# A change to a kernel

A Trainium2 kernel in Tile. Each change is traced through the code before it is run; then its result is given, and at the end why.

## The inputs

From the reference program:

~~~python
D_MODEL = 1024
BATCH = 1
SEQ = 1024
DEPTH = 1
HEAD_DIM = 64
NSA_HEADS = 8
NSA_KV = 2
NSA_REP = NSA_HEADS // NSA_KV
RWKV_HEADS = 8
NSA_WIDTH = NSA_HEADS * HEAD_DIM
RWKV_WIDTH = RWKV_HEADS * HEAD_DIM
MIX_WIDTH = NSA_WIDTH + RWKV_WIDTH
KV_WIDTH = NSA_KV * HEAD_DIM
ROPE_DIM = HEAD_DIM // 4
ROPE_THETA = 500000.0
CMP_BLOCK = 32
CMP_STRIDE = 16
CMP_HIDDEN = 256
SEL_BLOCK = 64
SEL_TOPK = 8
WINDOW = 512
Q_BLOCK = 128
DECAY_RANK = 64
ICLR_RANK = 64
RWKV_SHIFT_WIDTH = 3 * RWKV_WIDTH + DECAY_RANK + ICLR_RANK
IN_SIZES = (NSA_WIDTH, KV_WIDTH, KV_WIDTH, KV_WIDTH, KV_WIDTH, KV_WIDTH, KV_WIDTH,
            3 * NSA_HEADS, NSA_WIDTH, RWKV_SHIFT_WIDTH, RWKV_WIDTH)
IN_WIDTH = sum(IN_SIZES)
SCALE = HEAD_DIM ** -0.5
RMS_EPS = 1e-6
GN_EPS = 64e-5
NEG_INF = -1e30
FORCE_BONUS = 1e3
kernel_name = "hymba_nsa_rwkv7_hybrid"
_drawn_inputs = setup_inputs
def setup_inputs(seed: int = 0) -> dict:
    key = jax.random.key(seed)
    ks = jax.random.split(key, 24)
    f32 = jnp.float32
    def nrm(k, shape, scale):
        return jax.random.normal(k, shape, f32) * scale
    L = DEPTH
    return {
        "x": nrm(ks[0], (BATCH, SEQ, D_MODEL), 1.0),
        "norm_g": 1.0 + nrm(ks[1], (L, D_MODEL), 0.05),
        "w_in": nrm(ks[2], (L, D_MODEL, IN_WIDTH), D_MODEL ** -0.5),
        "cmp_pos_k": nrm(ks[3], (L, CMP_BLOCK, HEAD_DIM), 0.1),
        "cmp_w1_k": nrm(ks[4], (L, CMP_BLOCK * HEAD_DIM, CMP_HIDDEN), (CMP_BLOCK * HEAD_DIM) ** -0.5),
        "cmp_w2_k": nrm(ks[5], (L, CMP_HIDDEN, HEAD_DIM), CMP_HIDDEN ** -0.5),
        "cmp_pos_v": nrm(ks[6], (L, CMP_BLOCK, HEAD_DIM), 0.1),
        "cmp_w1_v": nrm(ks[7], (L, CMP_BLOCK * HEAD_DIM, CMP_HIDDEN), (CMP_BLOCK * HEAD_DIM) ** -0.5),
        "cmp_w2_v": nrm(ks[8], (L, CMP_HIDDEN, HEAD_DIM), CMP_HIDDEN ** -0.5),
        "shift_mu": jax.random.uniform(ks[9], (L, RWKV_SHIFT_WIDTH), f32),
        "decay_w0": jax.random.uniform(ks[10], (L, RWKV_WIDTH), f32, -4.0, 1.0),
        "decay_up": nrm(ks[11], (L, DECAY_RANK, RWKV_WIDTH), 0.1 * DECAY_RANK ** -0.5),
        "iclr_a0": nrm(ks[12], (L, RWKV_WIDTH), 0.5),
        "iclr_up": nrm(ks[13], (L, ICLR_RANK, RWKV_WIDTH), 0.5 * ICLR_RANK ** -0.5),
        "k_k": 0.85 + nrm(ks[14], (L, RWKV_WIDTH), 0.05),
        "k_a": 1.0 + nrm(ks[15], (L, RWKV_WIDTH), 0.05),
        "r_k": nrm(ks[16], (L, RWKV_WIDTH), 0.1),
        "gn_w": 1.0 + nrm(ks[17], (L, RWKV_WIDTH), 0.05),
        "gn_b": nrm(ks[18], (L, RWKV_WIDTH), 0.02),
        "w_out": nrm(ks[19], (L, MIX_WIDTH, D_MODEL), MIX_WIDTH ** -0.5),
        "final_g": 1.0 + nrm(ks[20], (D_MODEL,), 0.05),
    }
def setup_inputs(seed=0):
    import zlib
    import numpy as np
    out = dict(_drawn_inputs(seed))
    spreads = {}
    factors = {'cmp_pos_k': 8.0,
     'cmp_w1_k': 3.713,
     'cmp_w2_k': 3.753,
     'cmp_pos_v': 6.011,
     'decay_up': 8.0,
     'k_k': 6.378,
     'k_a': 2.952,
     'gn_w': 3.099,
     'gn_b': 7.681}
    for name, (base, spread) in spreads.items():
        noise = np.random.default_rng([zlib.crc32(name.encode()), seed]).standard_normal(out[name].shape)
        drawn = base * np.exp(spread * noise) if base else spread * noise
        out[name] = __import__('jax').numpy.asarray(drawn.astype(out[name].dtype))
    for name, factor in factors.items():
        out[name] = (out[name] * factor).astype(out[name].dtype)
    return out
~~~

## The kernel

This version passes the check below. Parts that the changes do not touch are left out, as marked.

~~~python
import math
from contextlib import ExitStack
import numpy as np
import concourse.bass as bass
import concourse.tile as tile
from concourse import mybir
from concourse.masks import make_identity
FT = mybir.dt.float32
FR = mybir.dt.float32r
BF = mybir.dt.bfloat16
I32 = mybir.dt.int32
AF = mybir.ActivationFunctionType
OP = mybir.AluOpType
# ... lines 14 to 16 left out
S = 1024
D = 1024
# ... lines 19 to 23 left out
def shape_constants():
# ... lines 25 to 28 left out
    inv = f32(500000.0) ** (-np.arange(half, dtype=f32) / f32(half))
# ... lines 30 to 63 left out
def trunk_kernel(ctx, tc, x, norm_g, w_in, cmp_pos_k, cmp_w1_k, cmp_w2_k, cmp_pos_v, cmp_w1_v,
# ... lines 65 to 67 left out
    V, A, G, T = nc.vector, nc.scalar, nc.gpsimd, nc.tensor
    def plain(a):
        return a.bitcast(FT) if a.dtype == FR else a
    def dma(o, i):
        return nc.sync.dma_start(plain(o), plain(i))
# ... lines 73 to 75 left out
    def pool(stack, name, side=None, space=None, bufs=1):
        kw = dict(name=name, bufs=bufs, reuse_waits="tile")
# ... lines 78 to 81 left out
        return stack.enter_context(tc.tile_pool(**kw))
    const = ctx.enter_context(tc.tile_pool(name="const", bufs=1, side="left"))
    small = ctx.enter_context(tc.tile_pool(name="small", bufs=2, side="left"))
    dram = ctx.enter_context(tc.tile_pool(name="dram", bufs=1, space=DRAM))
    proj_stack, start_stack, rwkv_stack, elem_stack = (ExitStack() for _ in range(4))
    pj = pool(proj_stack, "pj", "left")
# ... lines 88 to 90 left out
    def st(dt=FT, name="st"):
        return pj.tile([128, 512], dt, tag="st", name=name, bufs=3)
    def mm(o, l, r, start=True, stop=True):
        return T.matmul(o, l, r, start=start, stop=stop)
# ... lines 95 to 155 left out
        V.tensor_scalar(ii, v.bitcast(I32), 1, None, op0=OP.arith_shift_right)
# ... lines 157 to 173 left out
    dQ = dram.tile([512, S], FT, name="dQ")
    dU = dram.tile([128, 3, 512], FR, name="dU")
    dG = dram.tile([2, 40, S], FR, name="dG")
    dQH = dram.tile([512, S], FR, name="dQH")
    dQL = dram.tile([512, S], FR, name="dQL")
    dKH = [dram.tile([128, S], FR, name=f"dKH{b}") for b in range(2)]
    dKL = [dram.tile([128, S], FR, name=f"dKL{b}") for b in range(2)]
    dKC = [dram.tile([128, S], FT, name=f"dKC{b}") for b in range(2)]
    dKF = [dram.tile([128, S], FT, name=f"dKF{b}") for b in range(2)]
# ... lines 183 to 190 left out
    wv = w_in.rearrange("l (k p) c -> p (l k) c", p=128)
    gt = const.tile([128, 8, 24], FT, name="gt")
    def start_stage():
        sp = pool(start_stack, "start", "right")
# ... lines 195 to 201 left out
        wh, wl = [], []
        raws = []
        for q in range(4):
            dma(xts[q + 1], xr[q + 1])
            raw = sp.tile([128, 2, 280], FT, name=f"vr{q}")
# ... lines 207 to 215 left out
        for raw in raws:
# ... lines 217 to 223 left out
        for t in range(8):
            xt = xts[t]
# ... lines 226 to 241 left out
            pv = p.rearrange("p (k t) -> p k t", t=128)
            A.activation(hh[half][:, :, o], pv, AF.Copy)
            V.tensor_tensor(hl[half][:, :, o], pv, hh[half][:, :, o].bitcast(FT), op=OP.subtract)
        for t in range(8):
            half, o = t // 4, slice((t % 4) * 128, (t % 4) * 128 + 128)
            if t == 5:
                prepare_constants(prow)
                G.tensor_copy(pair01, pair)
            p = psJ("pv")
            for k in range(8):
                a, b = hh[half][:, k, o], hl[half][:, k, o]
                mm(p[:, :280], a, wh[k], start=(k == 0), stop=False)
                mm(p[:, :280], b, wh[k], start=False, stop=False)
                mm(p[:, :280], a, wl[k], start=False, stop=(k == 7))
            vs_ = st()
            A.activation(vs_[:, 0:256], p[:, 0:256], AF.Copy)
# ... lines 258 to 260 left out
        V.tensor_scalar(gt, gt, 0.5, 0.5, op0=OP.mult, op1=OP.add)
        up = sp.tile([128, 3, 512], FR, name="up")
        for i in range(2):
            A.activation(up[:, i, :], ups[i], AF.Copy)
            r = slice(i * 64, i * 64 + 64)
            G.tensor_tensor(up[r, 2, :], ups[i][r], up[r, i, :].bitcast(FT), op=OP.subtract)
        dma(dU, up)
        ar_ = sp.tile([40, 2, S], FT, name="augr")
        dma(ar_, aug.rearrange("b p t -> p b t"))
# ... lines 270 to 320 stand in the diff
        def through(self, name):
            last = [g.name for g in self.groups].index(name)
            while self.at < last or (self.at == last and self.gen is not None):
                self.step(1)
    def shifted(i, outs):
        last = []
        def use(p, half):
            mt = pj.tile([128, 513], FT, tag="mt", name="mt", bufs=1)
            if half == 0:
                G.memset(mt[:, 0:1], 0.0)
            else:
                G.tensor_copy(mt[:, 0:1], last[0])
            A.activation(mt[:, 1:513], p, AF.Copy, scale=mu(i))
            if half == 0:
                last.append(small.tile([128, 1], FT, tag="last", name="last"))
                G.tensor_copy(last[0], mt[:, 512:513])
            V.scalar_tensor_tensor(outs[half], p, omm(i), mt[:, 0:512], op0=OP.mult, op1=OP.add)
        return use
    wS = pj.tile([128, S], FR, name="wS")
    aS = pj.tile([128, S], FR, name="aS")
    up_f = {}
    state = [None]
    HP = [slice(0, 64), slice(64, 128)]
    OP_ = [slice(64, 128), slice(0, 64)]
    def r2(name, bufs, shape=(128, 512), dt=FT):
        return rw.tile(list(shape), dt, tag=name, name=name, bufs=bufs)
    def e2(name, bufs, shape=(128, 512)):
        return re.tile(list(shape), FT, tag=name, name=name, bufs=bufs)
    def s2t():
        return e2("s2", 5)
    def psb1(tag, bufs=1):
        return lambda name: rps.tile([128, 512], FT, tag=tag, name=name, bufs=bufs)
    psE, psB, psN, psC, psY = psb1("E"), psb1("B", 2), psb1("N"), psb1("C"), psb1("Y")
    def v3(t, n=64):
        return t.rearrange("p (c t) -> p c t", t=n)
    FI = (slice(0, 256), slice(256, 512))
    def wkv_load(n):
        fp, qd = n // 4, n % 4
        ts_ = slice(qd * 256, qd * 256 + 256)
        rkv = [e2("mix" + "rkv"[i], 2) for i in range(3)]
        for i in range(3):
            dma(rkv[i].rearrange("p (f t) -> p f t", f=2),
                dM[i].rearrange("f p t -> p f t")[:, 2 * fp:2 * fp + 2, ts_])
        if qd == 0:
            up_f[fp] = rw.tile([128, 3, 256], FR, tag="up", name="up", bufs=1)
            dma(up_f[fp], dU[:, :, fp * 256:fp * 256 + 256])
        U[n] = dict(rkv=rkv)
    def wkv_elementwise(n):
        fp, qd = n // 4, n % 4
        r, k, v = U[n]["rkv"]
        hs = slice(qd * 256, qd * 256 + 256)
        up = up_f[fp]
        sq = s2t()
        for fi in range(2):
            A.activation(sq[:, FI[fi]], k[:, FI[fi]], AF.Square, scale=kkc(2 * fp + fi))
        p = psE("pss")
        for c in range(4):
# ... lines 378 to 383 stand in the diff
        p = psE("pw")
        for fi in range(2):
            fs = slice(fi * 128, fi * 128 + 128)
            mm(p[:, FI[fi]], up[:, 0, fs], wS[:, hs], stop=False)
            mm(p[:, FI[fi]], up[0:64, 2, fs], wS[0:64, hs], start=False)
        cum = s2t()
        for fi in range(2):
# ... lines 391 to 401 stand in the diff
            mm(p[:, FI[fi]], up[:, 1, fs], aS[:, hs], stop=False)
            mm(p[:, FI[fi]], up[64:128, 2, fs], aS[64:128, hs], start=False)
        th = s2t()
        for fi in range(2):
            A.activation(th[:, FI[fi]], p[:, FI[fi]], AF.Tanh, bias=ha0(2 * fp + fi), scale=0.5)
        yield
        pn = psE("pn")
        for c in range(4):
            T.transpose(pn[:, c * 128:(c + 1) * 128], rn[:, c * 128:(c + 1) * 128], ident)
        kkn = s2t()
        for fi in range(2):
            V.scalar_tensor_tensor(kkn[:, FI[fi]], k[:, FI[fi]], kkc(2 * fp + fi), pn[:, FI[fi]],
# ... lines 414 to 438 stand in the diff
        U[n].update(ar=ar, bk=bk, PC=PC, v=v, dg=dg)
        yield
        p = psE("pbon")
        mm(p, ones2, rk)
        sv = s2t()
        V.tensor_tensor(sv, p, v, op=OP.mult)
        dma(dS[n], sv)
        yield
    def wkv_products(n):
        u = U[n]
        ar, bk, v = u["ar"], u["bk"], u["v"]
        g = [r2(f"g{e}", 3, (128, 8, 2, 64)) for e in range(2)]
        cr = r2("cr", 1, (128, 8, 32))
        dA = dram.tile([2, 2, 8, 32, 32], FT, tag="dA", name="dA", bufs=2)
        dT = dram.tile([2, 2, 8, 32, 32], FT, tag="dT", name="dT", bufs=2)
        for q in range(2):
            p = [psB("pp"), psB("pp")]
            for c in range(4):
                for e in range(2):
                    l = bk[HP[e], q * 4 + c, e:e + 2, :].rearrange("p a t -> p (a t)")
                    mm(p[e][:, c * 128:(c + 1) * 128], l, ar[HP[e], q * 4 + c, :, :])
# ... lines 460 to 465 left out
        V.tensor_tensor(b2, b2, u["PC"].unsqueeze(2).to_broadcast([128, 8, 128]), op=OP.mult)
        b3 = bk[64:128, :, 2, :]
        G.tensor_tensor(b3, b3, u["PC"][64:128].unsqueeze(2).to_broadcast([64, 8, 64]), op=OP.mult)
# ... lines 469 to 479 left out
        tmp = r2("ltmp", 1, (128, 80))
        tt = r2("tt", 2, (128, 8, 64))
        yield
        for e in range(2):
            G.memset(tt[e * 64 + 32:e * 64 + 64, :, 0:32], 0.0)
        for j in range(31):
            m, n = j // 4 + 1, 31 - j
            tv = tmp[:, :m * n].rearrange("p (m n) -> p m n", n=n)
            G.tensor_tensor(tv, la[:, j:j + 1, j + 1:].to_broadcast([128, m, n]),
                            lt[:, :m, j:j + 1].to_broadcast([128, m, n]), op=OP.mult)
            G.tensor_tensor(lt[:, :m, j + 1:], lt[:, :m, j + 1:], tv, op=OP.add)
# ... lines 491 to 497 left out
                    dT[e, b].rearrange("c s t -> s c t"))
        u.update(g=g, tt=tt, cr=cr)
        yield
    def wkv_values(n):
        u = U[n]
# ... lines 503 to 508 stand in the diff
                T.transpose(p[e][:, c * 64:(c + 1) * 64],
                            bk[HP[e], c, e:e + 2, :].rearrange("p a t -> p (a t)"), ident[HP[e], HP[e]])
        for e in range(2):
            A.activation(bt[e].rearrange("p a b -> p (a b)"), p[e], AF.Copy)
        yield
        p = psB("pvt")
        for c in range(8):
            for e in range(2):
                mm(p[OP_[e], c * 64:(c + 1) * 64], v[HP[e], c * 64:(c + 1) * 64], center[HP[e], HP[e]])
        for e in range(2):
            A.activation(x1[e][OP_[e]].rearrange("p a b -> p (a b)"), p[OP_[e]], AF.Copy)
        u.update(x1=x1, bt=bt)
        yield
    def wkv_inverse(n):
        u = U[n]
        tt, cr = u["tt"], u["cr"]
        t11 = r2("t11", 1, (128, 8, 32))
        for e in range(2):
            rows = slice(e * 64, e * 64 + 32)
            V.transpose(t11[rows], tt[rows, :, 0:32])
        yield
        p = psN("px")
        for c in range(8):
            for e in range(2):
                rows, orow = slice(e * 64, e * 64 + 32), slice(e * 64 + 32, e * 64 + 64)
                mm(p[orow, c * 32:(c + 1) * 32], cr[rows, c, :], t11[rows, c, :])
        xs = t11
        for e in range(2):
            orow = slice(e * 64 + 32, e * 64 + 64)
            A.activation(xs[orow].rearrange("p a b -> p (a b)"), p[orow, :256], AF.Copy)
        yield
        p = psN("pt12")
        for c in range(8):
            for e in range(2):
                rows, orow = slice(e * 64, e * 64 + 32), slice(e * 64 + 32, e * 64 + 64)
                mm(p[rows, c * 32:(c + 1) * 32], xs[orow, c, :], tt[orow, c, 32:64])
        for e in range(2):
            rows = slice(e * 64, e * 64 + 32)
            V.tensor_copy(tt[rows, :, 32:64], p[rows, :256].rearrange("p (c t) -> p c t", t=32))
        yield
    def wkv_chain(n):
# ... lines 550 to 558 stand in the diff
            pc = psC("pc")
            pv = pc[:, 0:384].rearrange("p (f w) -> p f w", w=192)
            z = small.tile([128, 2, 64], FT, tag="z", name="z", bufs=1)
# ... lines 562 to 568 stand in the diff
                   stop=False)
            yield
            for fi, e in pairs:
                mm(pv[HP[e], fi, 64:128], tt[HP[e], sl[fi], :], z[HP[e], fi, :])
            to, at_ = (x1, c + 1) if c < 3 else (U[n + 1]["x1"], 0) if qd < 3 else (None, 0)
            if to:
# ... lines 575 to 589 stand in the diff
                   stop=(fi == 1))
            if c == 3:
                sq, y = r2("nq", 1), r2("ny", 1)
                A.activation(sq, py, AF.Square)
                for fi in range(2):
                    A.activation(y[:, FI[fi]], py[:, FI[fi]], AF.Copy, scale=gnw(2 * fp + fi))
                u.update(sq=sq, y=y)
            yield
    def wkv_norm(n):
        u = U[n]
        fp, qd, sq, y = n // 4, n % 4, u["sq"], u["y"]
        p = psN("pvar")
        for c in range(4):
# ... lines 603 to 608 stand in the diff
        pn = psN("pyn")
        for c in range(4):
            T.transpose(pn[:, c * 128:(c + 1) * 128], rs[:, c * 128:(c + 1) * 128], ident)
        sv = r2("nq", 1)
        dma(sv, dS[n])
        V.tensor_tensor(y, y, pn, op=OP.mult)
        for fi in range(2):
            V.scalar_tensor_tensor(y[:, FI[fi]], y[:, FI[fi]], gnb(2 * fp + fi), sv[:, FI[fi]],
                                   op0=OP.add, op1=OP.add)
        dma(dY.rearrange("f p t -> p f t")[:, 2 * fp:2 * fp + 2, qd * 256:qd * 256 + 256],
            y.rearrange("p (f t) -> p f t", f=2))
        yield
    def silu2(dst):
        def use(p, half):
            o = st(name="silu")
            A.activation(o, p, AF.Tanh, scale=0.5)
            V.scalar_tensor_tensor(o, o, 1.0, p, op0=OP.add, op1=OP.mult)
            dma(dst[:, half * 512:half * 512 + 512], o)
        return use
    def split_out(scale, dfull, dh, dl, rows0):
        def use(p, half):
            hs = slice(half * 512, half * 512 + 512)
            a, ah, al = st(FT, "spa"), st(FR, "sph"), st(FR, "spl")
            A.activation(a, p, AF.Copy, scale=scale)
# ... lines 633 to 641 left out
    def rotate(n, srcs, dhs, dls):
        rows = 16 * n
        ct, sn = c4([128, S], FT, "ropc"), c4([128, S], FT, "rops")
        for i, tb in enumerate((ct, sn)):
            dma(tb[:rows], rope[i:i + 1].to_broadcast([n, 16, S]))
        a, w = c4([128, S], FT, "ropa"), c4([128, S], FT, "ropw")
        per = n // len(srcs)
        for i, sr in enumerate(srcs):
            v = sr.rearrange("(h d) t -> h d t", d=64)
            dma(a[i * per * 16:(i + 1) * per * 16], v[:, 0:16, :])
            for h in range(per):
                o = (i * per + h) * 16
                dma(w[o:o + 8], v[h, 8:16, :])
                dma(w[o + 8:o + 16], v[h, 0:8, :])
        yield
        G.tensor_tensor(a[:rows], a[:rows], ct[:rows], op=OP.mult)
        G.tensor_tensor(w[:rows], w[:rows], sn[:rows], op=OP.mult)
        yield
        G.tensor_tensor(a[:rows], a[:rows], w[:rows], op=OP.add)
        h_, l_ = c4([128, S], FR, "roph"), c4([128, S], FR, "ropl")
        G.tensor_copy(h_[:rows], a[:rows])
        yield
        G.tensor_tensor(l_[:rows], a[:rows], h_[:rows].bitcast(FT), op=OP.subtract)
        for i in range(len(srcs)):
            for d, t in ((dhs[i], h_), (dls[i], l_)):
                dma(d.rearrange("(h d) t -> h d t", d=64)[:, 0:16, :],
                    t[i * per * 16:(i + 1) * per * 16])
        yield
    def compress(b, w1, w2):
        kc = []
        for g in range(2):
            k2 = c4([128, S], FT, "kc2")
            dma(k2[0:64, :], dKC[b][g * 64:g * 64 + 64, :])
            dma(k2[64:128, 0:1023], dKC[b][g * 64:g * 64 + 64, 1:1024])
            kc.append(k2.rearrange("p (b s) -> p s b", s=16))
        w1v = w1.rearrange("l (u p) c -> p (l u) c", p=128)
        w2t = cp.tile([128, 2, 64], FT, tag="w2", name="w2", bufs=1)
        dma(w2t, w2.rearrange("l (n p) d -> p (l n) d", p=128))
        s2 = cp.tile([128, 2, 126], FT, tag="cs2", name="cs2", bufs=1)
        def load(q):
            wt = c4([128, 4, 256], FT, "w1")
            dma(wt, w1v[:, q * 4:q * 4 + 4, :])
            return wt
        def pick(q):
# ... lines 686 to 702 stand in the diff
            wt = ready.pop(0)
            for u in range(4):
                for n in range(2):
                    mm(p[:, n * 126:n * 126 + 126], wt[:, u, n * 128:(n + 1) * 128],
                       xt[:, u].rearrange("p g b -> p (g b)"), start=(q == 0 and u == 0 and n == 0),
# ... lines 708 to 715 stand in the diff
        V.scalar_tensor_tensor(s2, s2, 1.0, p2, op0=OP.add, op1=OP.mult)
        yield
        p = psE("pcm2")
        if b == 0:
            G.memset(kcD, 0.0)
            for n in range(2):
                for e in range(2):
                    mm(p[e * 64:e * 64 + 64, :126], w2t[:, n, :], s2[:, n, :], start=(n == 0),
                       stop=(n == 1))
            for e in range(2):
                es = slice(e * 64, e * 64 + 64)
                A.activation(kcD[es, :, e, 0:63], p[es, :126].rearrange("p (g b) -> p g b", g=2),
                             AF.Copy, scale=0.5)
        else:
            V.memset(vc, 0.0)
            for n in range(2):
                for g in range(2):
                    mm(p[g * 64:g * 64 + 63, :64], s2[:, n, g * 63:g * 63 + 63], w2t[:, n, :],
                       start=(n == 0), stop=(n == 1))
            for g in range(2):
                A.activation(vc[g * 64:g * 64 + 63, :], p[g * 64:g * 64 + 63, :64], AF.Copy, scale=0.5)
        yield
    K1, K2, vt = {}, {}, []
    def load_keys(b):
        for g in range(2):
            gs = slice(g * 64, g * 64 + 64)
            k1 = ka.tile([128, S], FR, name=f"k1{b}{g}")
# ... lines 743 to 745 left out
        for g in range(2):
            gs = slice(g * 64, g * 64 + 64)
            k2 = ka.tile([104, S], FR, name=f"k2{b}{g}")
# ... lines 749 to 755 left out
    def load_queries(i, n):
        L = {"n": n}
# ... lines 758 to 762 left out
        L["q1"] = aq.tile([128, 8, 128], FR, tag="q1", name="q1", bufs=2)
        dma(L["q1"][0:64], hv)
        dma(L["q1"][64:128], lv)
        for b in range(2):
            L["q2", b] = aq.tile([104, 8, 128], FR, tag="q2", name="q2", bufs=3)
            if n == 0:
                G.tensor_copy(L["q2", b][0:64], L["q1"][0:64].bitcast(FT))
            else:
                dma(L["q2", b][0:64], hv)
        return L
    def compressed(i, L):
        p = psM("pcs")
        mm(p, identb, cmb[:, i:i + 1, :].to_broadcast([128, 8, 64]), stop=False)
        for j in range(4):
            mm(p[:, j * 128:(j + 1) * 128], L["qt"][:, j, :],
# ... lines 778 to 781 left out
        V.tensor_reduce(m8, s8, axis=AX.X, op=OP.max)
        pe = h2("pc", 2, (128, 8, 64))
        V.tensor_tensor(pe, s8, m8.unsqueeze(2).to_broadcast([128, 8, 64]), op=OP.subtract)
        A.activation(pe, pe, AF.Exp)
        z8 = sm.tile([128, 8], FT, tag="z8", name="z8")
        V.tensor_reduce(z8, pe, axis=AX.X, op=OP.add)
        V.reciprocal(z8, z8)
        if i == 0:
            V.tensor_scalar(z8, z8, row31, None, op0=OP.mult)
        gv = gt[:, i, :].rearrange("p (h b) -> p h b", b=3)[:, :, 0]
        pw = h2("pc", 2, (128, 4, 2, 64))
# ... lines 793 to 799 stand in the diff
            b4 = sp[:, :, 0:64].rearrange("p g (j k) -> p g j k", k=4)
            im = sm.tile([128, 2, 16], FT, tag="im", name="im")
            hf_ = sm.tile([128, 2, 16], FT, tag="imh", name="imh")
            V.tensor_reduce(im, a4[:, :, :, 0:3], axis=AX.X, op=OP.add)
            V.tensor_tensor(hf_, a4[:, :, :, 3], b4[:, :, :, 3], op=OP.add)
            V.scalar_tensor_tensor(im, hf_, 0.5, im, op0=OP.mult, op1=OP.add)
            V.tensor_tensor(im, im, impb[:, (i - 4) * 16:(i - 3) * 16].unsqueeze(1)
                            .to_broadcast([128, 2, 16]), op=OP.add)
# ... lines 808 to 819 left out
        V.tensor_tensor(pw.rearrange("p r g c -> p g r c"), pe.rearrange("p (g r) c -> p g r c", g=2),
                        pg.rearrange("p (g r) -> p g r", g=2).unsqueeze(3)
                        .to_broadcast([128, 2, 4, 64]), op=OP.mult)
# ... lines 823 to 838 left out
    def row_max(i, b, L):
        k0 = span(i, b)
# ... lines 841 to 843 left out
        q1 = L["q1"]
# ... lines 845 to 880 left out
        V.tensor_tensor(L["q2", b][64:104], p[64:104, None, :128].to_broadcast([40, 8, 128]),
                        rowsel[64:104, :].unsqueeze(2).to_broadcast([40, 8, 128]), op=OP.mult)
        yield
    def row_max_pieces(i, b):
        k0 = span(i, b)
# ... lines 886 to 890 left out
    class Branch:
# ... lines 892 to 909 left out
        def values(self, kt):
            if kt == 0:
                self.po = psO("po")
            pr = self.pr.pop(kt)
            for g in range(2):
                mm(self.po[g * 64:g * 64 + 64, :], vt[self.b][:, self.k0 + kt, g * 64:g * 64 + 64],
                   pr[:, g * 512:(g + 1) * 512], start=(kt == 0), stop=(kt == self.nk - 1))
            if kt == 0:
                self.acc = pr
            else:
                s = a2("acc", 2, (128, 1024)) if kt == 1 else self.acc
                G.tensor_tensor(s, self.acc, pr, op=OP.add)
                self.acc = s
            if kt == self.nk - 1:
                self.ps = a2("pos", 1)
                A.activation(self.ps, self.po, AF.Copy)
# ... lines 926 to 963 left out
    def load_w_out():
        wn = w_out.rearrange("l (n x) c -> (l n) x c", x=512)
        for k in (4, 5, 6, 7, 0, 1, 2, 3):
            raw = f4([128, D], FT, "wor")
            if k < 4:
                for g in range(2):
                    r0 = g * 256 + k * 64
# ... lines 971 to 991 left out
        G.tensor_tensor(yr, yr, sr, op=OP.mult)
        A.activation(yr, yr, AF.Copy, scale=0.5)
        split_mix(i, 4, yr)
    def output(i, tags=(0, 0)):
        mh, ml = mix[i]
        xt = f4([128, D], FT, "xt")
# ... lines 998 to 1037 left out
    def g_wda():
        ts = [None, None]
        sh = shifted(12, ts)
        def use(p, half):
# ... lines 1042 to 1044 left out
            lo = st(FR)
            A.activation(t[0:64], t[0:64], AF.Tanh)
            for r, o, d in ((HP[0], HP[1], wS), (HP[1], HP[0], aS)):
                A.activation(d[r, hs], t[r], AF.Copy)
                V.tensor_tensor(lo[r], t[r], d[r, hs].bitcast(FT), op=OP.subtract)
                dma(d[o, hs], lo[r])
        return Group("wda", [(C_WD, 128, 0)], use)
    def g_gr(f):
        return Group(f"gr{f}", [(C_GR + f * 128, 128, 0)], silu2(dSR[f]))
    def g_kc(b):
        def use(p, half):
            a = st(name="kca")
            A.activation(a, p, AF.Copy)
            dma(dKC[b][:, half * 512:half * 512 + 512], a)
        return Group(f"kc{b}", [((C_KC, C_VC)[b], 128, 0)], use)
    def g_k(b):
        return Group(("ks", "kw")[b], [((C_KS, C_KW)[b], 128, 0)], split_out(1.0, dKF[b], dKH[b], dKL[b], 0))
    def g_q(r):
        return Group(f"q{r}", [(C_Q + r * 128, 128, 0)], split_out(0.125, dQ, dQH, dQL, r * 128))
    def g_gn(r):
        return Group(f"gn{r}", [(C_GN + r * 64, 64, 0), (C_GN + 256 + r * 64, 64, 64)], silu2(dSG[r]))
    groups = ([g_wda()] + [g_rkv(f, i) for f in range(4) for i in range(3)] + [g_kc(0), g_kc(1)]
              + [g_k(0), g_k(1)] + [g_q(r) for r in range(4)] + [g_gn(r) for r in range(4)]
# ... lines 1068 to 1078 stand in the diff
            for _ in gen:
                pass
    def weave(n, sides, quota):
        chain = wkv_chain(n)
        for j in range(12):
            with tc.high_priority(offset=200000):
                next(chain)
            filler.step(quota // 2)
            for gen in sides.get(j, ()):
                piece(gen)
            filler.step(quota - quota // 2)
        whole(chain)
# ... lines 1091 to 1095 left out
    cmp_stack = ExitStack()
    def c4(shape, dt, name):
        return cp.tile(shape, dt, tag="c4", name=name, bufs=6)
    def load_masks():
        for h, (m, src) in enumerate(((maskb.rearrange("p a b -> p (a b)"), 0),
                                      (cmb.rearrange("p a b -> p (a b)"), L_CM))):
            lc = st(name="lc")
            dma(lc, late[:, src:src + 512])
            G.tensor_copy(m, lc)
    def open_keys():
        nonlocal cp
        elem_stack.close()
        cp = pool(cmp_stack, "cp", "right")
    cp = None
    filler.through("v1")
    wkv_load(0)
    wkv_load(1)
# ... lines 1113 to 1184 stand in the diff
    sm = pool(ctx, "sm", "right", bufs=2)
    ps = pool(ctx, "ps2", "right", PSUM)
    def psb(tag, bufs):
        return lambda name: ps.tile([128, 512], FT, tag=tag, name=name, bufs=bufs)
    psT, psS, psM = psb("T", 2), psb("S", 2), psb("M", 2)
    PEQ = {mybir.EngineType.PE}
    nmt = [[ka.tile([128, 104], FT, name=f"nm{b}{j}") for j in range(2)] for b in range(2)]
    for b in range(2):
        for j in range(2):
            G.memset(nmt[b][j][:, 0:96], 0.0)
# ... lines 1195 to 1197 left out
    G.memset(ones64, 1.0)
    keep = ka.tile([128, L_END - L_IMP], FT, name="keep")
    impb, row31, rowsel = keep[:, 0:64], keep[:, 64:65], keep[:, 65:73]
    aq_stack = ExitStack()
    aq = pool(aq_stack, "aq", "right")
    def h2(name, bufs, shape=(128, 512)):
        return aq.tile(list(shape), FT, tag=name, name=name, bufs=bufs)
    TILES = (1, 5, 4, 3, 6, 2, 7, 0)
    with tc.manual_schedule(engines=PEQ):
        L = load_queries(TILES[0], 0)
# ... lines 1208 to 1212 left out
        comp, rm0, rm1 = compressed(TILES[0], L), row_max(TILES[0], 0, L), row_max(TILES[0], 1, L)
        filler.step(36)
        for gen, n in ((comp, 10), (rm0, 5), (rm0, 5), (comp, 5), (rm0, 5), (rm0, 5), (comp, 5),
                       (rm1, 5), (rm1, 5), (rm1, 5), (rm1, 5), (rm0, 8), (rm1, 0)):
            next(gen)
            filler.step(n)
        for gen in (comp, rm0, rm1):
# ... lines 1220 to 1222 left out
    at = pool(ctx, "at", "left")
# ... lines 1224 to 1227 left out
        return pso.tile([128, 512], FT, tag="P", name=name, bufs=1)
    def a2(name, bufs, shape=(128, 512)):
        return at.tile(list(shape), FT, tag=name, name=name, bufs=bufs)
    def f4(shape, dt, name):
        return at.tile(shape, dt, tag="f4", name=name, bufs=2)
    def w4(shape, dt, name):
        return at.tile(shape, dt, tag="w4", name=name, bufs=16)
# ... lines 1235 to 1237 left out
    class Side:
        def __init__(self):
            self.pieces = []
        def add(self, gen, n, start=0.0, stop=1.0):
            for k in range(n):
                self.pieces.append((start + (stop - start) * (k + 0.5) / n, len(self.pieces), gen))
        def at(self, gen, steps, nk):
# ... lines 1245 to 1251 left out
    def run(br, side):
        for kt in range(br.nk):
            br.scores(kt)
            late_values.append((br, kt))
            side.emit((kt + 0.6) / br.nk)
            if len(late_values) > 1:
                u, k = late_values.pop(0)
                u.values(k)
            side.emit((kt + 1) / br.nk)
    before = None
    wout = load_w_out()
    with tc.manual_schedule(engines=PEQ):
        for n, i in enumerate(TILES):
# ... lines 1265 to 1268 left out
            for b in range(2):
                side = Side()
# ... lines 1271 to 1288 left out
            L = L1
# ... lines 1290 to 1302 left out
def kernel(**inputs):
# ... lines 1304 to 1308 left out
    for name in _INS + _CONST:
        a = np.ascontiguousarray(given[name])
        arrays[f"in_{name}_dram"] = a
        args.append(nc.dram_tensor(f"in_{name}_dram", a.shape, mybir.dt.from_np(a.dtype),
                                   kind="ExternalInput").ap())
    for i, (shape, dtype) in enumerate(_OUTS):
        dt = mybir.dt.from_np(np.dtype(dtype))
        args.append(nc.dram_tensor(f"out_{i}_dram", shape, dt, kind="ExternalOutput").ap())
# ... lines 1317 to 1321 left out
~~~

## The check

Each version is built for the chip and then run in the instruction-level simulator with its race detector on. The run must end, and the outputs must be finite and agree with the reference within bounds. A version can fail by a data race, a semaphore race, a deadlock, NaN or inf, wrong values, a read of memory that it has not written, or a refusal by the build. The simulator fills memory that was never written with NaN and refuses most reads of bytes that still belong to an earlier tile. Tile gives a tile its slot at its first write; tiles of one tag take their slots in the order in which the code first writes them, while other ready work may be reordered; a deadlock over slots is found when the kernel is built.

## Change 1, to the kernel above

~~~diff
--- before.py
+++ after.py
@@ -270,51 +270,65 @@
         ag = sp.tile([40, 2, S], FR, name="aug")
         A.activation(ag, ar_, AF.Copy)
         dma(dG.rearrange("b p t -> p b t"), ag)
-    def load_w(pieces, name, q):
-        ks = slice(4 * q, 4 * q + 4)
-        raw = pj.tile([128, 4, 128], FT, tag="wr", name=name + "r", bufs=1)
-        for src, n, dst in pieces:
-            dma(raw[:, :, dst:dst + n], wv[:, ks, src:src + n])
-        wh = pj.tile([128, 4, 128], FR, tag="wh", name=name + "h", bufs=3)
-        wl = pj.tile([128, 4, 128], FR, tag="wl", name=name + "l", bufs=3)
-        A.activation(wh, raw, AF.Copy)
-        V.tensor_tensor(wl, raw, wh.bitcast(FT), op=OP.subtract)
-        return wh, wl
+    def behind(later, earlier):
+        if earlier is not None:
+            tc.add_manual_dep(later.ins, earlier.ins.name,
+                              mybir.DependencyInfo(mybir.DependencyClass.Sync,
+                                                   mybir.DependencyReason.DATA), reason="buffer")
+        return later
     class Group:
         def __init__(self, name, pieces, use):
             self.name, self.pieces, self.use, self.w = name, pieces, use, []
-        def load(self, n):
-            while len(self.w) < n:
-                self.w.append(load_w(self.pieces, self.name, len(self.w)))
+        def fetch(self, q, after=None):
+            ks = slice(4 * q, 4 * q + 4)
+            self.raw = pj.tile([128, 4, 128], FT, tag="wr", name=self.name + "r", bufs=1)
+            for src, n, dst in self.pieces:
+                behind(dma(self.raw[:, :, dst:dst + n], wv[:, ks, src:src + n]), after)
+        def split(self, after=None):
+            wh = pj.tile([128, 4, 128], FR, tag="wh", name=self.name + "h", bufs=3)
+            wl = pj.tile([128, 4, 128], FR, tag="wl", name=self.name + "l", bufs=3)
+            behind(A.activation(wh, self.raw, AF.Copy), after)
+            self.w.append((wh, wl))
+            return behind(V.tensor_tensor(wl, self.raw, wh.bitcast(FT), op=OP.subtract), after)
         def run(self):
             for half in range(2):
                 p = psJ("p_" + self.name)
                 for k in range(8):
                     wh, wl = (t[:, k % 4, :] for t in self.w[k // 4])
                     a, b = hh[half][:, k, :], hl[half][:, k, :]
-                    mm(p, wh, a, start=(k == 0), stop=False)
-                    yield
-                    mm(p, wl, a, start=False, stop=False)
-                    yield
-                    mm(p, wh, b, start=False, stop=(k == 7))
+                    yield mm(p, wh, a, start=(k == 0), stop=False)
+                    yield mm(p, wl, a, start=False, stop=False)
+                    ins = mm(p, wh, b, start=False, stop=(k == 7))
                     if k == 7:
                         self.use(p, half)
-                    yield
+                    yield ins
     class Filler:
         def __init__(self, groups):
-            self.groups, self.at, self.gen = groups, -1, None
+            self.groups, self.at, self.gen, self.i, self.cut = groups, -1, None, 0, None
+        def weights(self, ins):
+            if self.at + 1 == len(self.groups):
+                return
+            g = self.groups[self.at + 1]
+            if self.i == 2:
+                g.fetch(0, self.cut)
+            elif self.i == 22:
+                g.fetch(1, g.split(ins))
+            elif self.i == 40:
+                self.cut = g.split(ins)
         def step(self, n):
             while n and self.at < len(self.groups):
                 if self.gen is None:
                     self.at += 1
                     if self.at == len(self.groups):
                         return
-                    self.groups[self.at].load(2)
-                    for g in self.groups[self.at + 1:self.at + 2]:
-                        g.load(1)
-                    self.gen = self.groups[self.at].run()
+                    if self.at == 0:
+                        for q in range(2):
+                            self.groups[0].fetch(q)
+                            self.cut = self.groups[0].split()
+                    self.gen, self.i = self.groups[self.at].run(), 0
                 try:
-                    next(self.gen)
+                    self.weights(next(self.gen))
+                    self.i += 1
                     n -= 1
                 except StopIteration:
                     self.gen = None
@@ -378,6 +392,7 @@
             mm(p[:, 2 * c:2 * c + 2], sq[:, c * 128:(c + 1) * 128], mi[:, 0:128:64])
         ss = small.tile([128, 8], FT, tag="kss", name="kss")
         V.tensor_scalar(ss, p[:, :8], 1e-24, None, op0=OP.max)
+        yield
         rn = s2t()
         rsqrt(small, ss, 8, "krs", v3(rn))
         yield
@@ -391,11 +406,11 @@
             A.activation(cum[:, FI[fi]], p[:, FI[fi]], AF.Tanh, bias=hw0(2 * fp + fi), scale=0.5)
         V.tensor_scalar(cum, cum, -0.5 * DECAY, -0.5 * DECAY, op0=OP.mult, op1=OP.add)
         V.tensor_tensor_scan(cum, rst, cum, 0.0, op0=OP.mult, op1=OP.add)
+        yield
         P = s2t()
         A.activation(P, cum, AF.Exp)
         iP = s2t()
         A.activation(iP, cum, AF.Exp, scale=-1.0)
-        yield
         p = psE("pa_")
         for fi in range(2):
             fs = slice(fi * 128, fi * 128 + 128)
@@ -414,25 +429,28 @@
                                    op0=OP.mult, op1=OP.mult)
         ar = r2("ar", 3, (128, 8, 2, 64))
         bk = e2("bk", 1, (128, 8, 3, 64))
-        kk3, P3, iP3, th3 = v3(kkn), v3(P), v3(iP), v3(th)
+        kk3, P3, iP3 = v3(kkn), v3(P), v3(iP)
         V.scalar_tensor_tensor(ar[:, :, 0, 1:], kk3[:, :, 1:], -1.0, P3[:, :, :63],
                                op0=OP.mult, op1=OP.mult)
         A.activation(ar[:, :, 0, 0:1], kk3[:, :, 0:1], AF.Copy, scale=-1.0)
+        G.tensor_tensor(ar[:, :, 1, :], v3(r), P3, op=OP.mult)
+        yield
+        th3 = v3(th)
         V.scalar_tensor_tensor(kkn, th, 1.0, kkn, op0=OP.add, op1=OP.mult)
         V.scalar_tensor_tensor(bk[:, :, 0, :], kk3, 0.5, iP3, op0=OP.mult, op1=OP.mult)
         for fi in range(2):
             V.tensor_scalar(th[:, FI[fi]], th[:, FI[fi]], ka2(2 * fp + fi), ka1(2 * fp + fi),
                             op0=OP.mult, op1=OP.add)
         G.tensor_tensor(th, th, k, op=OP.mult)
+        A.activation(bk[64:128, :, 2, :], bk[64:128, :, 0, :], AF.Copy)
+        yield
         V.tensor_tensor(bk[:, :, 1, :], th3, iP3, op=OP.mult)
-        A.activation(bk[64:128, :, 2, :], bk[64:128, :, 0, :], AF.Copy)
-        G.tensor_tensor(ar[:, :, 1, :], v3(r), P3, op=OP.mult)
+        PC = small.tile([128, 8], FT, tag="PC", name="PC", bufs=4)
+        V.tensor_copy(PC, P3[:, :, 63])
         rk = s2t()
         for fi in range(2):
             V.scalar_tensor_tensor(rk[:, FI[fi]], r[:, FI[fi]], rkc(2 * fp + fi), th[:, FI[fi]],
                                    op0=OP.mult, op1=OP.mult)
-        PC = small.tile([128, 8], FT, tag="PC", name="PC", bufs=4)
-        V.tensor_copy(PC, P3[:, :, 63])
         dg = r2("dg", 3, (128, 8, 64))
         G.tensor_tensor(dg, id2.unsqueeze(1).to_broadcast([128, 8, 64]),
                         PC.unsqueeze(2).to_broadcast([128, 8, 64]), op=OP.mult)
@@ -503,6 +521,9 @@
         bk, v = u["bk"], u["v"]
         x1 = [r2(f"x1{e}", 2, (128, 8, 64)) for e in range(2)]
         bt = [r2(f"bt{e}", 2, (128, 8, 64)) for e in range(2)]
+        if n % 4 == 0:
+            for e in range(2):
+                G.memset(x1[e][HP[e], 0:8:4, :], 0.0)
         p = [psB("pbt"), psB("pbt")]
         for c in range(8):
             for e in range(2):
@@ -550,9 +571,6 @@
         u = U[n]
         fp, qd = n // 4, n % 4
         g, x1, bt, tt, ar, dg = (u[k] for k in ("g", "x1", "bt", "tt", "ar", "dg"))
-        if qd == 0:
-            for e in range(2):
-                G.memset(x1[e][HP[e], 0:8:4, :], 0.0)
         py = psY("py")
         pairs = [(fi, e) for fi in range(2) for e in range(2)]
         for c in range(4):
@@ -562,7 +580,7 @@
             sl = (c, 4 + c)
             for fi, e in pairs:
                 mm(pv[HP[e], fi, 0:64], g[e][:, sl[fi], 0, :], x1[e][:, sl[fi], :])
-            V.tensor_copy(z, pv[:, :, 0:64])
+            gate["V"] = V.tensor_copy(z, pv[:, :, 0:64])
             for fi, e in pairs:
                 o = slice(sl[fi] * 64, sl[fi] * 64 + 64)
                 mm(py[HP[e], o], x1[e][HP[e], sl[fi], :], ar[HP[e], sl[fi], 1, :], start=(fi == 0),
@@ -575,15 +593,15 @@
                 for fi, e in pairs:
                     mm(pv[HP[e], fi, 128:192], dg[HP[e], sl[fi], :], x1[e][HP[e], sl[fi], :],
                        start=(fi == 0), stop=False)
-            V.tensor_copy(x1[0][HP[0], c:8:4, :], pv[HP[0], :, 64:128])
-            A.activation(x1[1][HP[1], c:8:4, :], pv[HP[1], :, 64:128], AF.Copy)
+            gate["V"] = V.tensor_copy(x1[0][HP[0], c:8:4, :], pv[HP[0], :, 64:128])
+            gate["A"] = A.activation(x1[1][HP[1], c:8:4, :], pv[HP[1], :, 64:128], AF.Copy)
             yield
             if to:
                 for fi, e in pairs:
                     mm(pv[HP[e], fi, 128:192], bt[e][:, sl[fi], :], x1[e][:, sl[fi], :],
                        start=False, stop=(fi == 1))
-                V.tensor_copy(to[0][HP[0], at_:8:4, :], pv[HP[0], :, 128:192])
-                A.activation(to[1][HP[1], at_:8:4, :], pv[HP[1], :, 128:192], AF.Copy)
+                gate["V"] = V.tensor_copy(to[0][HP[0], at_:8:4, :], pv[HP[0], :, 128:192])
+                gate["A"] = A.activation(to[1][HP[1], at_:8:4, :], pv[HP[1], :, 128:192], AF.Copy)
             for fi, e in pairs:
                 o = slice(sl[fi] * 64, sl[fi] * 64 + 64)
                 mm(py[HP[e], o], x1[e][:, sl[fi], :], g[e][:, sl[fi], 1, :], start=False,
@@ -603,6 +621,7 @@
             mm(p[:, 2 * c:2 * c + 2], sq[:, c * 128:(c + 1) * 128], mi[:, 0:128:64])
         vv = small.tile([128, 8], FT, tag="yss", name="yss")
         V.tensor_scalar(vv, p[:, :8], 1.0 / 64, 64e-5, op0=OP.mult, op1=OP.add)
+        yield
         rs = r2("nq", 1)
         rsqrt(small, vv, 8, "yrs", v3(rs))
         yield
@@ -686,17 +705,13 @@
             xt = cp.tile([128, 4, 2, 63], FT, tag="xc", name="xc", bufs=1)
             uh, o = q // 2, (q % 2) * 8
             pos = cols[:, 41 + 16 * b + 4 * q:45 + 16 * b + 4 * q]
-            for g in range(2):
-                V.tensor_tensor(xt[:, :, g, :], kc[g][:, o:o + 8:2, uh:uh + 63],
-                                pos.unsqueeze(2).to_broadcast([128, 4, 63]), op=OP.add)
+            for g, en in enumerate((V, G)):
+                en.tensor_tensor(xt[:, :, g, :], kc[g][:, o:o + 8:2, uh:uh + 63],
+                                 pos.unsqueeze(2).to_broadcast([128, 4, 63]), op=OP.add)
             return xt
-        yield
-        ready = [load(0)]
-        yield
-        ready.append(load(1))
+        ready = [load(q) for q in range(4)]
         yield
         xt = pick(0)
-        ready.append(load(2))
         yield
         p = psE("pcm")
         for q in range(4):
@@ -708,8 +723,6 @@
                        stop=(q == 3 and u == 3 and n == 1))
             if q < 3:
                 xt = pick(q + 1)
-                if q == 0:
-                    ready.append(load(3))
                 yield
         p2 = p[:, 0:252].rearrange("p (n c) -> p n c", n=2)
         A.activation(s2, p2, AF.Tanh, scale=0.5)
@@ -793,7 +806,7 @@
         if i >= 4:
             V.tensor_tensor(pe, pe, z8.unsqueeze(2).to_broadcast([128, 8, 64]), op=OP.mult)
             sp = sm.tile([128, 2, 68], FT, tag="sp", name="sp")
-            V.memset(sp[:, :, 0:4], 0.0)
+            tc.keep_in_program_order(V.memset(sp[:, :, 0:4], 0.0))
             V.tensor_reduce(sp[:, :, 4:68], pe.rearrange("p (g r) c -> p g c r", g=2),
                             axis=AX.X, op=OP.add)
             a4 = sp[:, :, 4:68].rearrange("p g (j k) -> p g j k", k=4)
@@ -1068,11 +1081,15 @@
               + [g_gr(r) for r in range(4)])
     groups = {g.name: g for g in groups}
     filler = Filler([groups[n] for n in
-                     ("wda r0 r1 k0 k1 v0 v1 kc0 kc1 r2 k2 r3 k3 v2 v3 ks kw q0 q1 q2 q3 "
+                     ("wda r0 r1 k0 k1 v0 v1 r2 k2 r3 k3 v2 v3 kc0 kc1 ks kw q0 q1 q2 q3 "
                       "gn1 gn0 gn2 gn3 gr0 gr1 gr2 gr3").split()])
     U = {}
+    gate = {}
     def piece(gen):
-        with tc.high_priority(offset=100000):
+        with ExitStack() as s_:
+            s_.enter_context(tc.high_priority(offset=100000))
+            for ins in gate.values():
+                s_.enter_context(tc.issue_after(ins.ins))
             return next(gen, None)
     def whole(gen):
         with tc.high_priority(offset=100000):
@@ -1113,72 +1130,83 @@
     whole(wkv_elementwise(0))
     whole(wkv_products(0))
     whole(wkv_values(0))
-    filler.through("kc0")
+    filler.through("r2")
     whole(wkv_elementwise(1))
-    filler.through("kc1")
+    filler.through("k2")
     prod = wkv_products(1)
     whole(prod)
-    filler.through("r2")
+    filler.through("r3")
     whole(wkv_inverse(0))
-    filler.through("k2")
+    filler.through("k3")
     load_masks()
-    with tc.manual_schedule(engines={mybir.EngineType.PE, mybir.EngineType.Pool}):
+    E = mybir.EngineType
+    with tc.manual_schedule(engines={E.PE, E.Pool, E.DVE, E.Activation}):
         keys = []
+        nxt_elem = wkv_load(2) or wkv_elementwise(2)
+        def call(f):
+            f()
+            yield
         for n in range(8):
             sides = {}
             def side(gen, *steps):
                 for j in steps:
                     sides.setdefault(j, []).append(gen)
+            elem = nxt_elem
+            if n < 7:
+                side(wkv_values(n + 1), 0, 1)
+                inv = wkv_inverse(n + 1)
+            if n < 6:
+                side(elem, *((0, 1, 2, 3, 3, 4, 5, 8) if n == 0 else (0, 1, 2, 3, 4, 5, 8)))
+            if 0 < n < 7:
+                side(prod, 0, 1, 2, 3, 4, 5)
             if n > 0:
-                side(wkv_norm(n - 1), 0, 3)
-            if 0 < n < 7:
-                side(prod, 0, 1, 2, 3, 4, 5, 6)
+                side(wkv_norm(n - 1), 0, 2, 4)
+            if n < 6:
+                prod = wkv_products(n + 2)
+                side(prod, 6, 7, 7, 10, 11)
+            if n < 5:
+                def ahead(n=n):
+                    if n == 1:
+                        filler.through("v3")
+                    wkv_load(n + 3)
+                nxt_elem = wkv_elementwise(n + 3)
+                side(call(ahead), 6)
+                side(nxt_elem, 11)
             if n < 7:
-                side(wkv_values(n + 1), 0, 1, 1)
-                side(wkv_inverse(n + 1), 9, 10, 11)
-            if n < 6:
-                if n == 2:
-                    filler.through("v3")
-                wkv_load(n + 2)
-                elem = wkv_elementwise(n + 2)
-                prod = wkv_products(n + 2)
-                side(elem, 0, 1, 2, 3, 8)
-                side(prod, 6, 7, 7, 11)
+                side(inv, 9, 10, 11)
             if n == 6:
-                filler.through("q3")
-                def first():
-                    open_keys()
-                    keys.append(rotate(4, dKF, dKH, dKL))
-                    next(keys[0])
-                    keys.append(compress(0, cmp_w1_k, cmp_w2_k))
-                    next(keys[1])
-                    yield
+                side(call(open_keys), 1)
+                def comp(b, w1, w2):
+                    keys.append(compress(b, w1, w2))
+                    next(keys[-1])
+                def rot(*a):
+                    keys.append(rotate(*a))
+                    next(keys[-1])
                 def nxt(k):
-                    next(keys[k])
-                    yield
-                def new(g):
-                    keys.append(g)
-                    next(g)
-                    yield
-                side(first(), 1)
-                for k, j in ((0, 4), (0, 5), (1, 5), (0, 6), (1, 6), (1, 7), (1, 8), (1, 9), (1, 10),
-                             (1, 11)):
-                    side(nxt(k), j)
+                    side(call(lambda: next(keys[k])), j)
+                side(call(lambda: comp(0, cmp_w1_k, cmp_w2_k)), 1)
+                for j in (4, 6, 7, 8, 9, 10):
+                    nxt(0)
+                side(call(lambda: comp(1, cmp_w1_v, cmp_w2_v)), 9)
+                j = 11
+                nxt(1)
             if n == 7:
-                side(nxt(1), 0)
-                side(new(rotate(8, [dQ], [dQH], [dQL])), 0)
-                side(new(compress(1, cmp_w1_v, cmp_w2_v)), 1)
-                for k, j in ((3, 2), (2, 3), (3, 3), (2, 4), (3, 4), (2, 5), (3, 5), (3, 6), (3, 7),
-                             (3, 8), (3, 9)):
-                    side(nxt(k), j)
+                for j in (0, 1, 2, 3, 4):
+                    nxt(1)
+                side(call(lambda: rot(4, dKF, dKH, dKL)), 1)
+                for j in (5, 6, 7):
+                    nxt(2)
+                side(call(lambda: (filler.through("q3"), rot(8, [dQ], [dQH], [dQL]))), 7)
+                for j in (9, 10, 11):
+                    nxt(3)
             weave(n, sides, (7, 7, 7, 8, 8, 8, 7, 7)[n])
         for g in keys:
             assert next(g, None) is None
         norm = wkv_norm(7)
         next(norm)
-        filler.step(6)
         next(norm)
-        whole(norm)
+        filler.step(12)
+        next(norm)
     cmp_stack.close()
     rwkv_stack.close()
     ka = pool(ctx, "ka", "right")
~~~

### Trace

1. Hunks in order.
- `load_w` becomes `fetch`/`split`, with `behind` edges; tags `wr` (1), `wh` and `wl` (3). `run` yields its matmul, and `Filler.weights` acts at i = 2, 22 and 40.
- `wkv_elementwise`: yields moved or added; the `th`, `bk`, `PC` and `ar` writes reordered; tags `s2` (5), `bk` (1), `ar` and `dg` (3).
- `x1` memset moved from `wkv_chain` to `wkv_values`.
- `gate` entries; `wkv_norm` gains a yield.
- `compress`: four `w1` tiles up front (`c4`, 6 slots), `pick` split over V and G.
- `keep_in_program_order` on a memset.
- Filler order; `piece` under `issue_after`; DVE and Activation join the manual schedule; new side steps; last filler count 6 to 12.

2. Weight buffers. Does the second split overwrite live weights? A group has 48 yields, i = 0..47. Its `w[0]` serves k = 0..3, at i = 0..11 and 24..35. The next group's first split at i = 22 takes the third slot, last used by the previous group's `w[1]`. Its second split at i = 40 takes this group's `w[0]` slot, whose last matmul is i = 35. `g.fetch(1, g.split(ins))` evaluates the split first, so the old `self.raw` is read before it is rebound. Group 0 is loaded at `if self.at == 0`; every later group has two entries by i = 40. Closed.

3. Is the `behind` edge the right way round? `add_manual_dep(later.ins, earlier.ins.name, ...)` passes the later instruction as the object and the earlier by name. Its meaning is the builder's, and no printed line contradicts it.

4. Elementwise trip counts. Yields follow `ss`, `rn`, the scan, `th`, `ar[..1]`, the `bk` copy, `U[n].update` and `sv`: eight pieces. n = 0 lists eight steps (0,1,2,3,3,4,5,8). Later passes list seven plus one at step 11 of the pass before. At n = 5 `elem` is elementwise(7), created at n = 4. Piece 7, which publishes `ar` and `bk`, falls at step 5; products(n+2) starts at step 6. Closed.

5. With DVE and ACT in program order, does `s2` block? Order: `sq, rn, cum, P, iP, th, kkn, rk, sv`. `th` takes the sixth turn after `sq` was read by `pss`; `kkn` follows the `rn` transposes; `rk` can use `cum`; `sv` has `iP` or `kkn` free, since `bk` 0 and 1 precede it. The next `sq` comes at step 11, after `sv` at step 8. Each `psE` tile is evacuated within its piece. In-place `th` is read through `th3` only after its Pool multiply, a tracked dependency. `PC` is written before `dg`. Closed.

6. `bk` has one slot. bk(n+2) is first written in piece 6, step 4. values(n+1) reads bk(n+1) at step 0, and products(n+1) had its bk pieces in the previous pass. ar(n+2), at step 3, takes the slot of ar(n-1), whose chain is done. Closed.

7. Loads. `wkv_load(n+3)` at step 6 takes the mix slots of n+1, whose last reader, `pvt`, is at step 1. At n = 1 it loads `up_f[1]` into a one-slot tag; elementwise(3) reads the old `up` in pieces 3 and 4, steps 1 and 2. `filler.through("v3")` precedes that load, as f = 2, 3 need. Closed.

8. Memset move. values(4) runs during chain(3), where `qd < 3` is false and `to` is None, so nothing else writes the x1(4) seed columns. values(0) precedes chain(0). The slot comes from x1(2), already consumed. Closed.

9. `tt` has two slots, so tt(n+2) replaces tt(n), last read by chain(n) in `mm(pv[HP[e], fi, 64:128], tt...)` at c = 3, chain piece 10. Products still total eleven steps: five from (6,7,7,10,11) plus six, against four plus seven. The piece moved from 11 to 10 follows `next(chain)` of step 10, so the last tt read is already ahead of it. Closed for that move.

10. `cr` has one slot, and inverse(n+1) reads it at step 10. If the left-out product lines first write cr(n+2) on V or A at step 7, that queue would stand before the chain copies of steps 8 and 9 that PE needs to reach step 10: a cycle. The writer is not printed. What can be said: if it evacuated the `psB` pair of the first q, the passing version would already hold both `psB` slots against PE's second q, because PE was in program order there too. A fault from this tag remains possible, not shown.

11. Norm: three pieces at 0, 2, 4. `rs` takes `nq` after `pvar` read `sq`, and `sv` takes it after the `pyn` transposes; the next `nq` and `ny` are at chain piece 11. Outside the loop, three `next(norm)` calls match three yields. Closed.

12. Key generators. `compress` now has seven yields: loads, pick(0), three in the q loop, s2, end. comp(0): step 1 plus 4,6,7,8,9,10 is seven. comp(1): 9, 11, then 0..4 is seven. rot(4): 1,5,6,7 is four; rot(8): 7,9,10,11 is four, matching `rotate`. `nxt` reads `j` when called, and `k` is its parameter, so no late binding bites. Keys are appended in the order comp0, comp1, rot4, rot8, matching indices 0..3. Closed.

13. `c4`, six slots. comp(0) fills all six: two `k2`, four `w1`. comp(1) asks at step 9, after comp(0)'s q = 3 matmuls in the same step. At n = 7 step 1, rot(4) wants four tiles with only two `w1` consumed. The other two are DMA first writes on SP, outside the manual set; they wait for comp(1)'s step 2, which uses nothing from rot(4). Pool first needs them at step 5. `w2` likewise: comp(1)'s DMA waits for comp(0)'s step 10 matmuls, which do not need it. `cs2` and `xc` are first written later, at tanh and at step 11. No cycle.

14. Pool closing. At n = 6 step 1 the list runs values, prod, `open_keys`, comp; elementwise(7) ended in pass 5 and values(7) has read `v`. Filler steps before n = 6 total 3·84 + 3·96 = 540; v2 through q3 need 480, so dKC, dKF and dQ are written. Closed.

15. Operands. `pick` on G reads SBUF `kc` and `cols` and writes SBUF `xt`; the Trainium skill's PSUM page bars GpSimd only from PSUM. The two engines write disjoint g slices. `gate` is filled by `next(chain)` before any `piece`, so `issue_after` always points backwards. Closed.

16. Weighing. No fault is established. The riskiest visible new access is rot(4)'s early use of `c4`, closed by its first Pool read at step 5. The remaining risk is a slot deadlock from a left-out first write on DVE or ACT, `cr` above all. The forecast is a pass, with deadlock as the alternative.

Verdict before the run: it passes the check (chance of passing: 66 in 100).

### Result

The version passed the check. It also gave the right result on a Trainium2 chip.

## Why change 1 passed

A near version deadlocked:

~~~text
DeadlockException: Deadlock detected!
Tile ropl_6362 (needed by I-6388, InstTensorTensor from kernel.py::681) is waiting for a slot of tag 'c4' of pool 'cp' (bufs=6); all of that tag's slots are held by ropa_6166, ropa_6300, ropc_6296, roph_6361, rops_6297, ropw_6301.
Tile sp_8055 (needed by I-8056, InstMemset from kernel.py::807) is waiting for a slot of tag 'sp' (without tag= or offset=, a tile's tag is its name) of pool 'sm' (bufs=2); all of that tag's slots are held by sp_6940, sp_7236.
Tile gr3r_6752 (needed by I-6753, InstDMACopy from kernel.py::72) is waiting for a slot of tag 'wr' of pool 'pj' (bufs=1); all of that tag's slots are held by gr3r_6690.
[cut]
~~~

From that version to this one (the hunks that bear on the fault; 8 others are left out):

~~~diff
--- before.py
+++ after.py
@@ -1191,6 +1197,6 @@
                 for j in (5, 6, 7):
                     nxt(2)
-                side(call(lambda: (filler.through("q3"), rot(8, [dQ], [dQH], [dQL]))), 4)
-                for j in (8, 9, 10):
+                side(call(lambda: (filler.through("q3"), rot(8, [dQ], [dQH], [dQL]))), 7)
+                for j in (9, 10, 11):
                     nxt(3)
             weave(n, sides, (7, 7, 7, 8, 8, 8, 7, 7)[n])
~~~

It holds because `rot(8, [dQ], [dQH], [dQL])` stands at step 7, behind the `nxt(2)` of that step. `rotate` first writes four `c4` tiles, then two more, `roph` and `ropl`, while `ropa` still lives: six tiles in all, on a tag of six slots.

The near version started rot(8) at step 4, ahead of rot(4)'s pieces at 5 to 7. First writes of one tag keep code order, so ropc_6296, rops_6297, ropa_6300 and ropw_6301 came before roph_6361 and ropl_6362. With ropa_6166 and roph_6361 they fill six slots. ropl_6362 is needed by I-6388, likely rot(4)'s subtract, the last reader of ropa_6166. rot(8)'s multiplies free its tables, but they are Pool work at step 8, behind that subtract at step 7, and Pool is in `manual_schedule`. That is the cycle.

At step 7 rot(4) has already written `ropl`, so rot(8)'s loads wait at most for the subtract and the output DMAs. The deciding rule is the first-write order of a tag together with Pool's program order, from the task's statement and the code; the message shows the holders. The `sp` and `wr` waits are likely consequences; the excerpt is cut, and the step move alone was not run.

The trace in hindsight. The forecast was right, but the trace never weighed rot(8) against rot(4) for `c4`, which is the risk the near version shows. Step 12 checked only its trip count and its index in `keys`, and step 13 stopped at rot(4).

Step 16 is false: "The riskiest visible new access is rot(4)'s early use of `c4`"; it is rot(8)'s four tiles, closed by starting at step 7 after `nxt(2)`.

Recounts hold: eight elementwise pieces, seven `compress` yields, four `rotate` yields, 540 filler steps against 480, two `w1` consumed at step 1.

Step 3 rested on the builder's unseen meaning of `add_manual_dep`. Steps 6, 9 and 10 leaned on left-out product lines. The pass settles the `cr` doubt of step 10 and the edge direction as far as the build goes.

To carry over. When generators sharing one slot tag are interleaved under a program-order schedule, list the first writes of all of them in code order, and check that a later generator's early tiles cannot fill the slots an earlier one still needs to finish.
